# A change to a kernel

A Trainium2 kernel in raw Bass. Each change is traced through the code before it is run; then its result is given, and at the end why.

## The inputs

From the reference program:

~~~python
D_MODEL = 1024
BATCH = 1
SEQ = 256
DEPTH = 2
N_HEADS = 16
QK_NOPE_DIM = 64
QK_ROPE_DIM = 32
QK_DIM = QK_NOPE_DIM + QK_ROPE_DIM
V_HEAD_DIM = 64
Q_LORA_RANK = 384
KV_LORA_RANK = 256
ROPE_THETA = 10000.0
Q_BLOCK = 128
HYENA_WIDTH = 1024
HYENA_ORDER = 2
SHORT_CONV_WIDTH = 3
FILTER_EMB_DIM = 33
FILTER_HIDDEN = 64
DECAY_TARGET = 1e-2
FAST_DECAY_PCT = 0.3
SLOW_DECAY_PCT = 1.5
N_EXPERTS = 16
EC_CAPACITY_FACTOR = 2
EXPERT_FF = 1408
N_BRANCHES = 2
RMS_EPS = 1e-6
COL_Q = 0
COL_KV = COL_Q + Q_LORA_RANK
COL_KROPE = COL_KV + KV_LORA_RANK
COL_HYENA = COL_KROPE + QK_ROPE_DIM
COL_GATE = COL_HYENA + (HYENA_ORDER + 1) * HYENA_WIDTH
IN_COLS = COL_GATE + N_BRANCHES * D_MODEL
kernel_name = "hybrid_mla_hyena_ec_moe_encoder"
~~~

The reference program's inputs, by name, type and shape:

~~~text
x: float32 [1, 256, 1024]
norm1_w: float32 [2, 1024]
w_in: float32 [2, 1024, 5792]
q_a_norm_w: float32 [2, 384]
w_q_b: float32 [2, 384, 1536]
kv_a_norm_w: float32 [2, 256]
w_kv_b: float32 [2, 256, 2048]
q_norm_w: float32 [2, 96]
k_norm_w: float32 [2, 96]
short_conv_w: float32 [2, 3, 3072]
short_conv_b: float32 [2, 3072]
filt_w1: float32 [2, 33, 64]
filt_b1: float32 [2, 64]
filt_freq1: float32 [2, 64]
filt_w2: float32 [2, 64, 64]
filt_b2: float32 [2, 64]
filt_freq2: float32 [2, 64]
filt_w3: float32 [2, 64, 2048]
filt_skip: float32 [2, 2, 1024]
w_attn_branch: float32 [2, 1024, 1024]
w_hyena_branch: float32 [2, 1024, 1024]
w_out: float32 [2, 1024, 1024]
norm2_w: float32 [2, 1024]
router_w: float32 [2, 1024, 16]
expert_w_gate: float32 [2, 16, 1024, 1408]
expert_w_up: float32 [2, 16, 1024, 1408]
expert_w_down: float32 [2, 16, 1408, 1024]
~~~

## The kernel

This version passes the check below. Parts that the changes do not touch are left out, as marked.

~~~python
from contextlib import ExitStack
import concourse.bass as bass
from concourse import mybir
F32 = mybir.dt.float32
ALU = mybir.AluOpType
ACT = mybir.ActivationFunctionType
AX = mybir.AxisListType
ds = bass.ds
P = 128
D, S, DEPTH = 1024, 256, 2
SB, DB = S // P, D // P
NH, NOPE, ROPE, VD = 16, 64, 32, 64
# ... lines 13 to 17 left out
E, FF = 16, 1408
CAP = 2 * S // E
GROUP = P // CAP
NG = E // GROUP
CT = P // CAP
FT = FF // CT
KF = [P, P, FT - 2 * P]
NF = 384
HW = 512
EPS = 1e-6
FREE = 1
# ... lines 29 to 38 left out
C_ID, C_F, C_IF = 0, 128, 128 + SB * NF
# ... lines 40 to 42 left out
C_ONES = C_IOTA + P
C_FEAT = C_ONES + 1
C_EPS = C_FEAT + S
C_N = C_EPS + 1
# ... lines 47 to 50 left out
PI_BELOW = 3.1415925
V_N1, V_QA, V_KVA = 0, DB, DB + QB
# ... lines 53 to 60 stand in the diff
          filt12, filt3, w_gate, w_up, w_down, out):
    with ExitStack() as ctx:
        def sb(name, cols):
            return ctx.enter_context(nc.sbuf_tensor(name, [P, cols], F32))
        def sem(name):
            return ctx.enter_context(nc.semaphore(name))
        ring = sb("ring", 2 * SLOT)
        R = sb("region", 12 * 1024)
        xt = sb("x", SB * D)
        xnT_t = sb("xnT", DB * S)
        uT_t = sb("uT", 24 * S)
        aT_t = sb("attnT", DB * S)
        W = sb("work", 3072)
        cst = sb("consts", C_N)
        vec = sb("vec", V_N)
        fvec = sb("fvec", W_N)
        qkw = sb("qkw", 2 * QK)
        small = sb("small", 340)
        ps_t = ctx.enter_context(nc.psum_tensor("ps", [P, 8, 512], F32))
        def bank(b, n=512, off=0, rows=P, row0=0):
            return ps_t[row0:row0 + rows, b, off:off + n]
# ... lines 82 to 88 left out
        q_t = R[:, 0:SB * NH * QK].rearrange("p (b c) -> p b c", b=SB)
        q4 = R[:, 0:SB * NH * QK].rearrange("p (b h c) -> p b h c", b=SB, h=NH)
# ... lines 91 to 102 stand in the diff
        lat = W[:, 0:SB * LAT].rearrange("p (b c) -> p b c", b=SB)
        latT = W[:, SB * LAT:SB * LAT + 5 * S].rearrange("p (i s) -> p i s", s=S)
# ... lines 105 to 112 stand in the diff
        gm_t = W[:, 1024:2048].rearrange("p (t c) -> p t c", t=2)
        qsq = uT_t[:, 3072:6144].rearrange("p (b h c) -> p b h c", b=SB, h=NH)
# ... lines 115 to 119 left out
        o_sb = uT_t[:, 1024:2048]
        pick = uT_t[:, 2048:2304].rearrange("p (b c) -> p b c", b=SB)
# ... lines 122 to 137 stand in the diff
        ssqk = small[:, 12:76]
        rqk = small[:, 76:140]
# ... lines 140 to 146 left out
        kt = small[:, 286:288]
        hsum, hinv, hskip = small[:, 288:304], small[:, 304:320], small[:, 320:336]
# ... lines 149 to 155 stand in the diff
            a = UNIT0 + unit_slot(n) * UNIT
            return ring[:, a:a + UNIT]
        def unit8(n):
            return unit(n).rearrange("p (i c) -> p i c", i=DB)
        wkv = unit(0).rearrange("p (i c) -> p i c", i=KVB)
# ... lines 161 to 172 stand in the diff
        aff_dve affT_psum pos_dve pos_psum
# ... lines 174 to 184 stand in the diff
                    if n == 0:
                        sp.wait_ge(s["kv_psum"], (L + 1) * 8)
                    elif n < 7:
                        sp.wait_ge(s["proj_psum"], L * 24 + 4 * n)
                    elif n < 15:
                        sp.wait_ge(s["branch_psum"], L * 8 + (4 if n < 11 else 8))
                    else:
                        sp.wait_ge(s["wout_psum"], L * 4 + 2 * (n - 14))
                sp.wait_ge(s["post_dve"], L * 4 + FREE)
                sp.dma_start(vec[:, :], vecs[L]).then_inc(s["vec_in"], 16)
                sp.dma_start(qkw[:, :], qkw_in[ds(L, 1), :].to_broadcast([P, 2 * QK])).then_inc(s["qkw_in"], 16)
                sp.wait_ge(s["gate_done"], L * E + FREE)
                sp.dma_start(ring[:, 0:M2AT], w_lat[L]).then_inc(s["wlat_in"], 16)
# ... lines 198 to 206 stand in the diff
                    if n == 3:
                        sp.wait_ge(s["q_psum"], (L + 1) * 6)
                    if n >= RING:
                        unit_is_used(n - RING)
                    sp.dma_start(unit(n), units_in[L, n]).then_inc(unit_in[unit_slot(n)], 16)
                def load_gate(e):
                    sp.dma_start(wg, w_gate[L * E + e].rearrange("(i p) f -> p i f", p=P)).then_inc(s["wg_in"], 16)
                def load_up(e):
                    sp.dma_start(wu, w_up[L * E + e].rearrange("(i p) f -> p i f", p=P)).then_inc(s["wu_in"], 16)
                def load_down(e):
                    w = w_down[L * E + e].rearrange("(j f) d -> f j d", j=CT)
                    sp.dma_start(wd[:, :, 0, :], w[0:P]).then_inc(s["wd_in"], 16)
# ... lines 219 to 229 stand in the diff
                    sp.wait_ge(s["up_done"], L * E + e + FREE)
                    load_up(e)
                    sp.wait_ge(s["o_psum"], L * E + e + FREE)
                    load_down(e)
            sp.wait_ge(s["x_dve"], DEPTH * E * 4 + FREE)
            sp.dma_start(out.rearrange("a (b p) d -> p (a b) d", p=P), x3).then_inc(s["out_done"], 16)
            sp.wait_ge(s["out_done"], 16)
        @block.gpsimd
        def _(pool):
            with pool.Fori(0, DEPTH) as L:
                pool.wait_ge(s["qkw_scaled"], L + 1)
# ... lines 241 to 245 left out
        @block.tensor
# ... lines 247 to 252 stand in the diff
                pe.wait_ge(s["consts_in"], 16)
                pe.wait_ge(s["xn_ready"], L + 1)
                for b in range(4):
                    for c in range(4):
# ... lines 257 to 266 stand in the diff
                for t in range(SB):
# ... lines 268 to 275 left out
                def next_block():
# ... lines 277 to 281 left out
                    if b >= 2:
                        pe.wait_ge(s["conv_dve"], L * 24 + b - 1)
# ... lines 284 to 287 left out
                def half_block(b, k):
                    n, j = 1 + b // 4, b % 4
                    for i in range(4 * k, 4 * k + 4):
                        m = mm(bank(b % 2, S), unit8(n)[:, i, j * P:(j + 1) * P], xnT[:, i],
                               start=i == 0, stop=i == DB - 1)
# ... lines 293 to 301 stand in the diff
                    for t in range(SB):
# ... lines 303 to 305 left out
                pe.wait_ge(s["wqb_in"], 16 * (L + 1))
                pe.wait_ge(s["latT_dve"], 2 * (L + 1))
                pe.wait_ge(s["latT_act"], L + 1)
                for g in range(6):
                    t, c = g // 3, g % 3
                    if g >= 4:
                        pe.wait_ge(s["conv_dve"], L * 24 + g - 3)
# ... lines 313 to 331 left out
                for h in range(NH + 1):
# ... lines 333 to 358 left out
                    if h >= 1:
                        pe.wait_ge(s["pT_dve"], L * NH + g + 1)
                        if g % 2 == 0 and g >= 2:
                            pe.wait_ge(s["oT_act"], L * (NH // 2) + g // 2)
                        for kb in range(SB):
# ... lines 364 to 400 stand in the diff
                        pe.wait_ge(s["post_dve"], L * 4 + it - 1 + FREE)
# ... lines 402 to 431 left out
                for i in range(DB):
                    c, j = i // 4, i % 4
                    for g in range(4):
# ... lines 435 to 442 left out
                        src = (xnT, xnT, aT, uT)[g]
# ... lines 444 to 465 left out
                pe.wait_ge(s["fvec_in"], 16 * (L + 1))
                pe.wait_ge(s["xn2T_dve"], 2 * (L + 1))
                pe.wait_ge(s["xn2T_act"], 2 * (L + 1))
                for i in range(DB):
                    m = mm(bank(4, S, rows=E), fvec[:, W_RT + i * E:W_RT + (i + 1) * E], aT[:, i],
# ... lines 471 to 480 stand in the diff
                m.then_inc(s["affT_psum"], 1)
                pe.wait_ge(s["consts_in"], 16)
                pe.wait_ge(s["pos_dve"], L + 1)
# ... lines 484 to 490 stand in the diff
                    for i in range(DB):
# ... lines 492 to 495 left out
                    pe.wait_ge(s["xs_dve"], L * NG + g + 1 + FREE)
                    for q in range(GROUP):
# ... lines 498 to 515 left out
                        pe.wait_ge(s["wd_in"], 48 * n + 48)
                        pe.wait_ge(s["hT_dve"], n + 1)
                        pe.wait_ge(s["o_act"], n + FREE)
                        pe.wait_ge(s["o_dve"], n + FREE)
                        for c in range(2):
                            for b in range(3):
                                for j in range(CT):
                                    m = mm(bank(c, rows=CAP, row0=CAP * j),
# ... lines 524 to 529 stand in the diff
                            if k == 0:
                                pe.wait_ge(s["o_act"], n + 1 + FREE)
                            if k == 1:
                                pe.wait_ge(s["o_dve"], n + 1 + FREE)
# ... lines 534 to 539 stand in the diff
            def conv(L, b):
                ch = uT_block(b)
# ... lines 542 to 547 stand in the diff
            for n in ("sil_act", "o_act"):
                act.sem_inc(s[n], FREE)
            with act.Fori(0, DEPTH) as L:
                act.wait_ge(s["x_dve"], L * E * 4 + FREE)
                for t in range(SB):
                    af(W[:, t * D:(t + 1) * D], x3[:, t], ACT.Square, accum_out=n1[:, t:t + 1])
                act.drain()
                af(n1[:, 2:4], n1[:, 0:2], ACT.Sqrt, bias=eps, scale=1.0 / D).then_inc(s["norm1_rms"], 1)
                act.wait_ge(s["vec_in"], 16 * (L + 1))
                for b in (1, 3):
                    act.wait_ge(s["xnT_psum"], L * 4 + b + 1)
# ... lines 559 to 566 stand in the diff
                    af(uT_t[:, t * KSC + QR:t * KSC + QR + KVR], bank(4 + 2 * t, KVR), ACT.Square,
                       accum_out=lr[:, 2 + t:3 + t])
                act.drain()
                af(lr[:, 4:6], lr[:, 0:2], ACT.Sqrt, bias=eps, scale=1.0 / QR)
                af(lr[:, 6:8], lr[:, 2:4], ACT.Sqrt, bias=eps, scale=1.0 / KVR).then_inc(s["lat_rms"], 1)
                conv(L, 0)
                act.wait_ge(s["latT_psum"], L * 3 + 2)
# ... lines 574 to 581 stand in the diff
                    act.wait_ge(s["q_psum"], L * 6 + g + 1)
                    af(qsq_flat[:, g * 512:(g + 1) * 512], bank((3 + g) % 7), ACT.Square)
                    af(q_t[:, t, c * 512:(c + 1) * 512], bank((3 + g) % 7), ACT.Copy).then_inc(s["q_act"], 1)
                for t in range(SB):
                    act.wait_ge(s["kv_dve"], L * 8 + 4 * t + 2)
                    af(ksq[:, t], k4[:, t, :, 0:NOPE], ACT.Square).then_inc(s["ksq_act"], 1)
# ... lines 588 to 590 left out
                af(rqk[:, :], ssqk[:, :], ACT.Sqrt, bias=eps, scale=1.0 / QK).then_inc(s["qkrms_act"], 1)
# ... lines 592 to 594 left out
                for h in range(NH + 1):
                    if h < NH:
                        act.wait_ge(s["qkT_psum"], L * NH + h + 1)
                        af(qkT[0:QK, h % 2], bank(2, rows=QK), ACT.Copy).then_inc(s["qkT_act"], 1)
# ... lines 599 to 605 left out
                    if h >= 1 and h % 2 == 0:
# ... lines 607 to 627 stand in the diff
                        m = af(z_t[:, it % 2, t], bank(t), ACT.Copy)
# ... lines 629 to 631 left out
                for it in range(4):
# ... lines 633 to 636 left out
                    af(prod2[64:128, 2], prod2[0:64, 1], ACT.Copy).then_inc(s["shift_act"], 1)
                for i in range(DB):
# ... lines 639 to 641 left out
                    af(sg[:, i % 2], bank(2 * (i % 2)), ACT.Sigmoid).then_inc(s["sig_act"], 1)
# ... lines 643 to 645 left out
                act.drain()
                af(n2[:, 2:4], n2[:, 0:2], ACT.Sqrt, bias=eps, scale=1.0 / D).then_inc(s["norm2_rms"], 1)
                act.wait_ge(s["fvec_in"], 16 * (L + 1))
                for b in (1, 3):
                    act.wait_ge(s["xn2T_psum"], L * 4 + b + 1)
# ... lines 651 to 663 stand in the diff
                    act.wait_ge(s["gselT_psum"], n + 1)
# ... lines 665 to 670 stand in the diff
            recip, copy, reduce = nc.vector.reciprocal, nc.vector.tensor_copy, nc.vector.tensor_reduce
            def conv(L, b):
# ... lines 673 to 675 left out
                stt(uT[:, ch, 1:S], bank(pb, S - 1), vec[:, V_CW + ch:V_CW + ch + 1], uT[:, ch, 1:S],
                    ALU.mult, ALU.add)
# ... lines 678 to 688 stand in the diff
                ts(turns, turns, ROUND, None, ALU.subtract)
                dve.drain()
                src = a
                for part in TWO_PI_PARTS:
                    stt(rest, turns, -part, src, ALU.mult, ALU.add)
                    dve.drain()
                    src = rest
                ts(rest, rest, PI_BELOW, -PI_BELOW, ALU.min, ALU.max).then_inc(s["arg_dve"], 1)
            def rope(T, A, B, cos, sin, swap=None):
                tt(A, T, cos, ALU.mult)
                tt(B[:, :, 0], T[:, :, 1], sin, ALU.mult)
                tt(B[:, :, 1], T[:, :, 0], sin, ALU.mult)
# ... lines 701 to 706 stand in the diff
                dve.wait_ge(s["norm1_rms"], L + 1)
                recip(n1[:, 0:2], n1[:, 2:4])
                dve.drain()
# ... lines 710 to 712 left out
                dve.wait_ge(s["vec_in"], 16 * (L + 1))
                for b in (0, 2):
                    dve.wait_ge(s["xnT_psum"], L * 4 + b + 1)
# ... lines 716 to 722 stand in the diff
                recip(lr[:, 0:4], lr[:, 4:8])
                dve.drain()
# ... lines 725 to 733 left out
                dve.wait_ge(s["latT_psum"], L * 3 + 3)
# ... lines 735 to 741 stand in the diff
                krA2 = small[:, 204:268].rearrange("p (b c) -> p b c", b=SB)
                tt(krA2, kraw, kraw, ALU.mult)
                tt(kr2, kraw, qkw[:, QK + NOPE:2 * QK].unsqueeze(1).to_broadcast([P, SB, ROPE]), ALU.mult)
                dve.drain()
                reduce(kss, krA2, AX.X, ALU.add)
                dve.drain()
# ... lines 748 to 750 left out
                for g in range(8):
                    t, c = g // 4, g % 4
                    dve.wait_ge(s["kv_psum"], L * 8 + g + 1)
                    src = bank((3 + g % 6) % 7)
# ... lines 755 to 793 left out
                for h in range(NH + 1):
# ... lines 795 to 808 left out
                    if h >= 1:
                        dve.wait_ge(s["pT_psum"], L * NH + g + 1)
# ... lines 811 to 849 stand in the diff
                    tt(prod[:, 1], bank(3), sp_[1], ALU.mult)
                    tt(prod[:, 3], bank(3), sp_[0], ALU.mult)
                    tt(prod2[:, 0], bank(4), sp_[2], ALU.mult)
                    tt(prod2[:, 1], bank(4), sp_[3], ALU.mult).then_inc(s["prod_dve"], 1)
                def spectrum(it):
                    dve.drain()
# ... lines 856 to 900 left out
                dve.drain()
# ... lines 902 to 904 left out
                dve.wait_ge(s["fvec_in"], 16 * (L + 1))
                for b in (0, 2):
                    dve.wait_ge(s["xn2T_psum"], L * 4 + b + 1)
                    for i in (2 * b, 2 * b + 1):
                        m = ts(aT[:, i], bank(b, S, (i % 2) * S), fvec[:, W_N2 + i:W_N2 + i + 1], None, ALU.mult)
# ... lines 910 to 915 stand in the diff
                dve.wait_ge(s["lexp_act"], L + 1)
                recip(lmax[:, 2:4], lmax[:, 2:4])
                dve.drain()
# ... lines 919 to 924 stand in the diff
                for _ in range(CAP // 8):
                    nc.vector.max(top8, work)
                    dve.drain()
                    nc.vector.match_replace(work, top8, work, -1.0)
                    dve.drain()
                ts(picked, work, 0.0, None, ALU.is_lt)
                dve.drain()
                nc.vector.tensor_tensor_scan(rank, picked, picked, 0.0, ALU.add, ALU.max)
                dve.drain()
                tt(ptok, rank, picked, ALU.mult)
                dve.drain()
                ts(ptok, ptok, 1.0, None, ALU.subtract).then_inc(s["pos_dve"], 1)
# ... lines 937 to 943 stand in the diff
                               pos[:, t, ds(g * GROUP, GROUP)].unsqueeze(2).to_broadcast([P, GROUP, CAP]),
                               ALU.is_equal)
                    m.then_inc(s["pick_dve"], 1)
                    dve.wait_ge(s["xs_psum"], L * NG + g + 1)
# ... lines 948 to 952 left out
                    for q in range(GROUP):
# ... lines 954 to 959 left out
                        dve.wait_ge(s["sil_act"], n + 1 + FREE)
                        dve.wait_ge(s["up_done"], n + 1 + FREE)
                        tt(hid_e, sil, bank(3, FT), ALU.mult).then_inc(s["hid_dve"], 1)
                        dve.wait_ge(s["hT_psum"], n + 1)
                        copy(hT[:, 0:2 * P], bank(5, 2 * P))
                        copy(hT[0:KF[2], 2 * P:3 * P], bank(5, P, 2 * P, rows=KF[2])).then_inc(s["hT_dve"], 1)
                        dve.wait_ge(s["o_psum"], n + 1 + FREE)
                        copy(o_sb[:, 512:1024], bank(1)).then_inc(s["o_dve"], 1)
                        for k in range(4):
                            t, c = k // 2, k % 2
# ... lines 970 to 975 stand in the diff
    th = np.pi * (2 * k + 1) / NF
# ... lines 977 to 992 left out
    pos = np.arange(S, dtype=f32)
# ... lines 994 to 1002 left out
    decay = np.exp(-tau[:, None] * delta[None]).astype(f32)
    decay = np.ascontiguousarray(decay.reshape(SB, P, D).transpose(1, 0, 2))
    return c, decay
def kernel(**inputs):
# ... lines 1007 to 1010 left out
    def cols(v):
# ... lines 1012 to 1023 stand in the diff
    kv0, rope0, hy0 = QR, QR + KVR, QR + KVR + ROPE
# ... lines 1025 to 1028 left out
    def half(w, c0):
        return w[..., c0:c0 + HW].reshape(DEPTH, P, UNIT)
    w_a, w_h, w_o = k_major(a["w_attn_branch"]), k_major(a["w_hyena_branch"]), k_major(a["w_out"])
    for c in range(2):
        units += [half(w_in, hy0 + p * D + c * HW) for p in range(3)]
# ... lines 1034 to 1047 stand in the diff
    nc = bacc.Bacc("TRN2", target_bir_lowering=False, num_devices=1)
    arrays, args = {}, []
# ... lines 1050 to 1057 left out
~~~

## The check

Each version is built for the chip and then run in the instruction-level simulator with its race detector on. The run must end, and the outputs must be finite and agree with the reference within bounds. A version can fail by a data race, a semaphore race, a deadlock, NaN or inf, wrong values, a read of memory that it has not written, or a refusal by the build. The simulator fills memory that was never written with NaN and refuses most reads of bytes that still belong to an earlier tile. The race detector takes semaphore waits and drains, with what follows from them, as order. Queue order serves between TensorE's matmuls and transposes, except in the row-tile case below; on another engine it does not order a compute instruction's write after an earlier compute instruction's read, whatever the distance. It also counts as data races, when nothing orders them, two engines on one PSUM bank and 32-partition quadrant, reads included; two matmuls from different row tiles of one tiling mode into one bank and quadrant; and two Pool instructions in which different Q7 cores both read or both write the same 16 partitions, the cores being counted from each operand's start partition. A wait on an engine's compute instruction covers its earlier compute instructions. Most reads of SBUF or PSUM bytes last written under another tensor's name are refused, padding included.

## Change 1, to the kernel above

~~~diff
--- before.py
+++ after.py
@@ -53,8 +53,7 @@
 V_CW = V_KVA + KVB
 V_CB = V_CW + 3 * 24
 V_SKIP = V_CB + 24
-V_FB1 = V_SKIP + 16
-V_N = V_FB1 + 4
+V_N = V_SKIP + 16
 W_N2, W_RT = 0, DB
 W_N = DB + DB * E
 def build(nc, x_in, vecs, fvecs, qkw_in, consts_in, decay_in, w_lat, w_q_b, units_in,
@@ -91,12 +90,6 @@
         k0 = SB * NH * QK
         k4 = R[:, k0:2 * k0].rearrange("p (b h c) -> p b h c", b=SB, h=NH)
         v_t = R[:, 2 * k0:2 * k0 + SB * D].rearrange("p (b c) -> p b c", b=SB)
-        w3 = R[0:64, 8192:8192 + 2048]
-        w12 = R[0:64, 10240:10432]
-        h2T = R[0:64, 10432:10432 + S]
-        h1T = R[0:64, 10688:10688 + S]
-        rr = R[0:64, 10944:10944 + 768]
-        habs = R[:, 10688:11712]
         spec = R[:, 0:8192].rearrange("p (n b c) -> p n b c", n=2, b=4)
         z_t = R[:, 8192:10240].rearrange("p (h b c) -> p h b c", h=2, b=SB)
         prod = R[:, 10240:12288].rearrange("p (k c) -> p k c", k=4)
@@ -105,8 +98,17 @@
         p_t = W[:, 0:1024].rearrange("p (t b k) -> p t b k", t=2, b=SB)
         pT_t = W[:, 1024:2048].rearrange("p (t b k) -> p t b k", t=2, b=SB)
         qkT = W[:, 2048:3072].rearrange("p (t c) -> p t c", t=2)
+        w3 = aT_t[0:64, :]
         decay = W[:, 0:2048].rearrange("p (b c) -> p b c", b=SB)
+        w12 = W[0:64, 2048:2244]
+        w12v = W[0:64, 2240:2244]
+        rr = W[0:64, 2244:3012]
+        h1T = uT_t[0:64, 0:S]
+        h2T = uT_t[0:64, 5264:5264 + S]
         hflt = W[:, 2048:3072].rearrange("p (b c) -> p b c", b=SB)
+        habs = uT_t[:, 3904:4928]
+        spec_out = uT_t[:, 5520:5520 + HW]
+        spec_first = R[:, 8192:8192 + 3 * HW].rearrange("p (f c) -> p f c", f=3)
         yT_t = W[:, 0:1536].rearrange("p (b c) -> p b c", b=3)
         prod2 = W[:, 1536:3072].rearrange("p (b c) -> p b c", b=3)
         sg = W[:, 0:1024].rearrange("p (t c) -> p t c", t=2)
@@ -122,16 +124,17 @@
         gsel = uT_t[:, 2304:2560].rearrange("p (b c) -> p b c", b=SB)
         gselT = uT_t[:, 2560:2816]
         sil = uT_t[:, 2816:2816 + FT]
-        hid_e = uT_t[:, 3200:3200 + FT]
-        hT = uT_t[:, 3584:3584 + 3 * P]
-        lgT = uT_t[0:E, 4096:4096 + S]
-        work = uT_t[0:E, 4352:4352 + S]
-        rank = uT_t[0:E, 4608:4608 + S]
-        picked = uT_t[0:E, 4864:4864 + S]
-        ptok = uT_t[0:E, 5120:5120 + S]
-        top8 = uT_t[0:E, 5376:5384]
-        aff = uT_t[:, 5400:5400 + SB * E].rearrange("p (b e) -> p b e", b=SB)
-        pos = uT_t[:, 5440:5440 + SB * E].rearrange("p (b e) -> p b e", b=SB)
+        hid_e = uT_t[:, 3168:3168 + FT]
+        hT = uT_t[:, 3520:3520 + 3 * P]
+        lgT = uT_t[0:E, 3904:3904 + S]
+        work = uT_t[0:E, 4160:4160 + S]
+        rank = uT_t[0:E, 4416:4416 + S]
+        picked = uT_t[0:E, 4672:4672 + S]
+        ptok = uT_t[0:E, 4928:4928 + S]
+        top8 = uT_t[0:E, 5184:5192]
+        aff = uT_t[:, 5200:5200 + SB * E].rearrange("p (b e) -> p b e", b=SB)
+        pos_flat = uT_t[:, 5232:5232 + SB * E]
+        pos = pos_flat.rearrange("p (b e) -> p b e", b=SB)
         ones = cst[:, C_ONES:C_ONES + 1]
         n1 = small[:, 0:4]
         lr = small[:, 4:12]
@@ -149,7 +152,6 @@
         krB = uT_t[:, 2600:2664].rearrange("p (b t c) -> p b t c", b=SB, t=2)
         qsq_rows = uT_t[:, 3072:6144].rearrange("p (r c) -> p r c", c=QK)
         ksq_rows = aT_t[:, :].rearrange("p (r c) -> p r c", c=NOPE)
-        pos_flat = uT_t[:, 5440:5440 + SB * E]
         m1 = ring[:, 0:M2AT].rearrange("p (i c) -> p i c", i=DB)
         m2 = ring[:, M2AT:M2AT + QB * NH * QK].rearrange("p (i c) -> p i c", i=QB)
         def unit(n):
@@ -161,12 +163,13 @@
         wg = ring[:, 0:SLOT].rearrange("p (i f) -> p i f", i=DB)
         wu = ring[:, SLOT:2 * SLOT].rearrange("p (i f) -> p i f", i=DB)
         wd = R[:, :].rearrange("p (j b d) -> p j b d", j=CT, b=3)
-        names = """x_in consts_in vec_in fvec_in qkw_in filt_in decay_in wlat_in wqb_in wg_in wu_in wd_in out_done
+        spec_dram = nc.dram_tensor("spectra", (4, 3, P, HW), F32, kind="Internal").ap()
+        names = """x_in consts_in vec_in fvec_in qkw_in w12_in filt_in wlat_in wqb_in wg_in wu_in wd_in out_done
         norm1_rms xn_ready xnT_psum xnT_dve xnT_act lat_psum lat_rms lat_ready latT_psum latT_dve latT_act
         filt_psum arg_dve sin_act q_psum q_act kv_psum kv_dve ksq_act qkss_dve qkrms_act qw_pool qkw_scaled qk_ready
         proj_psum conv_act conv_dve
         qkT_psum qkT_act score_psum max_dve exp_act p_dve pT_psum pT_dve pv_psum oT_act
-        f3_psum h_dve habs_act dft_psum hsum_psum spec_dve swap_act
+        f3_psum h_dve habs_act dft_psum hsum_psum hsum_dve spec_dve spec_stored
         zT_psum z_act zf_psum prod_dve shift_act yf_dve y_psum post_dve
         gate_psum branch_psum sig_act merged_dve
         wout_psum xmid_dve norm2_rms xn2_dve xn2T_psum xn2T_dve xn2T_act lgT_psum lgT_dve lg_psum lmax_dve lexp_act
@@ -174,11 +177,15 @@
         pick_dve xs_psum xs_dve gsel_dve gselT_psum gselT_act gate_done up_done sil_act hid_dve hT_psum hT_dve
         o_psum o_act o_dve y2_psum x_dve""".split()
         s = {n: sem(n) for n in names}
+        spec_in = [sem(f"spec_in{i}") for i in range(4)]
         unit_in = [sem(f"unit_in{i}") for i in range(RING)]
         block = ctx.enter_context(nc.Block())
         @block.sync
         def _(sp):
             sp.dma_start(cst[:, :], consts_in).then_inc(s["consts_in"], 16)
+            sp.dma_start(w12, filt12[0]).then_inc(s["w12_in"], 16)
+            sp.dma_start(w3, filt3[0]).then_inc(s["filt_in"], 16)
+            sp.dma_start(decay, decay_in).then_inc(s["filt_in"], 16)
             sp.dma_start(x3, x_in.rearrange("a (b p) d -> p (a b) d", p=P)).then_inc(s["x_in"], 16)
             with sp.Fori(0, DEPTH) as L:
                 def unit_is_used(n):
@@ -198,9 +205,6 @@
                 sp.dma_start(m2, w_q_b[L].rearrange("(i p) c -> p i c", p=P)).then_inc(s["wqb_in"], 16)
                 sp.wait_ge(s["up_done"], L * E + FREE)
                 sp.dma_start(unit(0), units_in[L, 0]).then_inc(unit_in[unit_slot(0)], 16)
-                sp.wait_ge(s["o_psum"], L * E + FREE)
-                sp.dma_start(w12, filt12[L]).then_inc(s["filt_in"], 16)
-                sp.dma_start(w3, filt3[L]).then_inc(s["filt_in"], 16)
                 sp.wait_ge(s["xs_dve"], L * NG + FREE)
                 sp.dma_start(fvec[:, :], fvecs[L]).then_inc(s["fvec_in"], 16)
                 for n in range(1, NU):
@@ -219,11 +223,15 @@
                     sp.dma_start(wd[:, :, 1, :], w[P:2 * P]).then_inc(s["wd_in"], 16)
                     sp.dma_start(wd[0:KF[2], :, 2, :], w[2 * P:FT]).then_inc(s["wd_in"], 16)
                 sp.wait_ge(s["post_dve"], (L + 1) * 4 + FREE)
+                sp.dma_start(w12, filt12[L + 1]).then_inc(s["w12_in"], 16)
                 load_down(0)
                 unit_is_used(15)
                 load_gate(0)
                 unit_is_used(16)
                 load_up(0)
+                sp.wait_ge(s["lgT_psum"], L + 1)
+                sp.dma_start(w3, filt3[L + 1]).then_inc(s["filt_in"], 16)
+                sp.dma_start(decay, decay_in).then_inc(s["filt_in"], 16)
                 with sp.Fori(1, E) as e:
                     sp.wait_ge(s["gate_done"], L * E + e + FREE)
                     load_gate(e)
@@ -247,6 +255,46 @@
         def _(pe):
             mm = nc.tensor.matmul
             tp = nc.tensor.transpose
+            def hidden_layer(layer, k):
+                if k == 0:
+                    pe.wait_ge(s["w12_in"], 16 * (layer + 1))
+                    pe.wait_ge(s["consts_in"], 16)
+                    mm(bank(7, S), w12[0:33, 0:P], cst[0:33, C_FEAT:C_FEAT + S],
+                       start=True, stop=True).then_inc(s["filt_psum"], 1)
+                else:
+                    pe.wait_ge(s["sin_act"], 2 * layer + 1)
+                    mm(bank(7, S), w12[:, 64:64 + P], h1T, start=True, stop=True).then_inc(s["filt_psum"], 1)
+            def filter_time(layer, g, b):
+                pe.wait_ge(s["filt_in"], 32 * (layer + 1))
+                pe.wait_ge(s["sin_act"], 2 * layer + 2)
+                pe.wait_ge(s["consts_in"], 16)
+                cols = ds(g * HW, HW)
+                for t in range(SB):
+                    m = mm(bank(b + t), h2T[:, t * P:(t + 1) * P], w3[:, cols], start=True, stop=True)
+                m.then_inc(s["f3_psum"], 1)
+            def filter_block(f, b):
+                for t in range(SB):
+                    m = mm(bank(b), cst[:, C_F + t * NF + f * P:C_F + t * NF + (f + 1) * P],
+                           hflt[:, t], start=t == 0, stop=t == SB - 1)
+                m.then_inc(s["dft_psum"], 1)
+            def filter_sums(fit, b):
+                pe.wait_ge(s["habs_act"], fit + 1)
+                for j in range(4):
+                    for t in range(SB):
+                        m = mm(bank(b, 1, j), habs[:, t * HW + j * P:t * HW + (j + 1) * P], ones,
+                               start=t == 0, stop=t == SB - 1)
+                m.then_inc(s["hsum_psum"], 1)
+            hidden_layer(0, 0)
+            hidden_layer(0, 1)
+            for g in range(4):
+                if g >= 1:
+                    pe.wait_ge(s["hsum_dve"], g)
+                filter_time(0, g, 0)
+                pe.wait_ge(s["h_dve"], g + 1)
+                for f in range(3):
+                    filter_block(f, 2 + f)
+                filter_sums(g, 5)
+            pe.wait_ge(s["hsum_dve"], 4)
             for n in ("gate_done", "up_done", "o_psum"):
                 pe.sem_inc(s[n], FREE)
             with pe.Fori(0, DEPTH) as L:
@@ -257,10 +305,6 @@
                         i, t = 2 * b + c // 2, c % 2
                         m = tp(bank(b, P, c * P), xn[:, t, i * P:(i + 1) * P], ident)
                     m.then_inc(s["xnT_psum"], 1)
-                pe.wait_ge(s["consts_in"], 16)
-                pe.wait_ge(s["filt_in"], 32 * (L + 1))
-                mm(bank(7, S), w12[0:33, 0:P], cst[0:33, C_FEAT:C_FEAT + S],
-                   start=True, stop=True).then_inc(s["filt_psum"], 1)
                 pe.wait_ge(s["wlat_in"], 16 * (L + 1))
                 pe.wait_ge(s["xnT_dve"], 2 * (L + 1))
                 pe.wait_ge(s["xnT_act"], 2 * (L + 1))
@@ -293,9 +337,6 @@
                     return m
                 next_block()()
                 next_block()()
-                pe.wait_ge(s["consts_in"], 16)
-                pe.wait_ge(s["sin_act"], 2 * L + 1)
-                mm(bank(7, S), w12[:, 64:64 + P], h1T, start=True, stop=True).then_inc(s["filt_psum"], 1)
                 pe.wait_ge(s["lat_ready"], L + 1)
                 for i in range(5):
                     c0 = i * P if i < QB else QR + ROPE + (i - QB) * P
@@ -364,37 +405,6 @@
                             m = mm(bank(7, S, rows=VD, row0=VD * (g % 2)), v_t[:, kb, g * VD:(g + 1) * VD],
                                    pT_t[:, g % 2, kb], start=kb == 0, stop=kb == SB - 1)
                         m.then_inc(s["pv_psum"], 1)
-                pe.wait_ge(s["conv_dve"], (L + 1) * 24)
-                pe.wait_ge(s["oT_act"], (L + 1) * (NH // 2))
-                def filter_time(it):
-                    n, c = it // 2, it % 2
-                    if it == 0:
-                        pe.wait_ge(s["sin_act"], 2 * L + 2)
-                    if it >= 2:
-                        pe.wait_ge(s["h_dve"], L * 4 + it - 1)
-                    for t in range(SB):
-                        m = mm(bank(2 * (it % 2) + t), h2T[:, t * P:(t + 1) * P],
-                               w3[:, n * D + c * HW:n * D + (c + 1) * HW], start=True, stop=True)
-                    m.then_inc(s["f3_psum"], 1)
-                filter_time(0)
-                for it in range(4):
-                    if it < 3:
-                        filter_time(it + 1)
-                    pe.wait_ge(s["h_dve"], L * 4 + it + 1)
-                    if it >= 1:
-                        pe.wait_ge(s["spec_dve"], L * 16 + 4 * it)
-                    for f in range(3):
-                        for t in range(SB):
-                            m = mm(bank(5 + f), cst[:, C_F + t * NF + f * P:C_F + t * NF + (f + 1) * P],
-                                   hflt[:, t], start=t == 0, stop=t == SB - 1)
-                    m.then_inc(s["dft_psum"], 1)
-                    pe.wait_ge(s["habs_act"], L * 4 + it + 1)
-                    for j in range(4):
-                        for t in range(SB):
-                            m = mm(bank(4, 1, j), habs[:, t * HW + j * P:t * HW + (j + 1) * P], ones,
-                                   start=t == 0, stop=t == SB - 1)
-                    m.then_inc(s["hsum_psum"], 1)
-                pe.wait_ge(s["spec_dve"], (L + 1) * 16)
                 def to_spectrum(it):
                     n, c = it // 2, it % 2
                     if it >= 2:
@@ -471,10 +481,12 @@
                            start=i == 0, stop=i == DB - 1)
                 m.then_inc(s["lgT_psum"], 1)
                 pe.wait_ge(s["consts_in"], 16)
+                hidden_layer(L + 1, 0)
                 pe.wait_ge(s["lgT_dve"], L + 1)
                 for t in range(SB):
                     m = tp(bank(5, E, t * E), lgT[:, t * P:(t + 1) * P], ident[0:E, 0:E])
                 m.then_inc(s["lg_psum"], 1)
+                hidden_layer(L + 1, 1)
                 pe.wait_ge(s["aff_dve"], L + 1)
                 for t in range(SB):
                     m = tp(bank(6, P, t * P, rows=E), aff[:, t], ident)
@@ -484,7 +496,9 @@
                 for t in range(SB):
                     m = tp(bank(7, E, t * E), ptok[:, t * P:(t + 1) * P], ident[0:E, 0:E])
                 m.then_inc(s["pos_psum"], 1)
-                with pe.Fori(0, NG) as g:
+                with pe.Fori(0, 2) as order, pe.Fori(0, 2) as half:
+                    g = order * 2 + half
+                    fit = (L + 1) * 4 + g
                     pe.wait_ge(s["pick_dve"], L * NG + g + 1)
                     pe.wait_ge(s["o_act"], L * E + g * GROUP + FREE)
                     pe.wait_ge(s["o_dve"], L * E + g * GROUP + FREE)
@@ -524,6 +538,11 @@
                                            hT[0:KF[b], b * P + CAP * j:b * P + CAP * (j + 1)],
                                            wd[0:KF[b], j, b, c * 512:(c + 1) * 512], start=b == 0, stop=b == 2)
                         m.then_inc(s["o_psum"], 1)
+                        if q == 1:
+                            pe.wait_ge(s["h_dve"], fit + 1)
+                        elif q == 2:
+                            pe.wait_ge(s["hsum_dve"], fit + 1)
+                        pe.wait_ge(s["spec_dve"], fit * 3 + max(q - 1, 0))
                         pe.wait_ge(s["gselT_act"], n + 1)
                         for k in range(4):
                             t, c = k // 2, k % 2
@@ -534,6 +553,15 @@
                             pe.wait_ge(s["x_dve"], n * 4 + max(k - 1, 0) + FREE)
                             mm(bank(6 + k % 2), gselT[:, t * P:(t + 1) * P], o_sb[:, c * 512:(c + 1) * 512],
                                start=True, stop=True).then_inc(s["y2_psum"], 1)
+                        pe.wait_ge(s["x_dve"], n * 4 + 4 + FREE)
+                        if q == 0:
+                            filter_time(L + 1, g, 6)
+                        else:
+                            if q == 1:
+                                pe.wait_ge(s["h_dve"], fit + 1)
+                            filter_block(q - 1, 6)
+                        if q == 1:
+                            filter_sums(fit, 7)
         @block.scalar
         def _(act):
             af = nc.scalar.activation
@@ -542,6 +570,21 @@
                 act.wait_ge(s["proj_psum"], L * 24 + b + 1)
                 af(uT[:, ch], bank(b % 2, S), ACT.Identity, bias=vec[:, V_CB + ch:V_CB + ch + 1],
                    scale=vec[:, V_CW + 24 + ch:V_CW + 25 + ch]).then_inc(s["conv_act"], 1)
+            def sine(layer, k):
+                act.wait_ge(s["arg_dve"], 2 * layer + k + 1)
+                af((h1T, h2T)[k], rr[:, 2 * S:3 * S], ACT.Sin).then_inc(s["sin_act"], 1)
+            def magnitude(fit):
+                act.wait_ge(s["h_dve"], fit + 1)
+                af(habs, W[:, 2048:3072], ACT.Abs).then_inc(s["habs_act"], 1)
+            def store_spectrum(fit, g, f, src):
+                act.wait_ge(s["spec_dve"], fit * 3 + f + 1)
+                act.dma_start(spec_dram[g, f], src).then_inc(s["spec_stored"], 16)
+            sine(0, 0)
+            sine(0, 1)
+            for g in range(4):
+                magnitude(g)
+                for f in range(3):
+                    store_spectrum(g, g, f, spec_first[:, f])
             act.wait_ge(s["x_in"], 16)
             act.wait_ge(s["consts_in"], 16)
             eps = cst[:, C_EPS:C_EPS + 1]
@@ -559,8 +602,6 @@
                     for i in (2 * b, 2 * b + 1):
                         m = af(xnT[:, i], bank(b, S, (i % 2) * S), ACT.Copy, scale=vec[:, V_N1 + i:V_N1 + i + 1])
                     m.then_inc(s["xnT_act"], 1)
-                act.wait_ge(s["arg_dve"], 2 * L + 1)
-                af(h1T, rr[:, 2 * S:3 * S], ACT.Sin).then_inc(s["sin_act"], 1)
                 act.wait_ge(s["lat_psum"], L + 1)
                 for t in range(SB):
                     af(uT_t[:, t * KSC:t * KSC + QR], bank(3 + 2 * t, QR), ACT.Square, accum_out=lr[:, t:t + 1])
@@ -574,8 +615,6 @@
                 af(latT[:, 2], bank(3, S), ACT.Copy, scale=vec[:, V_QA + 2:V_QA + 3])
                 af(latT[:, 3], bank(3, S, S), ACT.Copy, scale=vec[:, V_KVA:V_KVA + 1]).then_inc(s["latT_act"], 1)
                 conv(L, 1)
-                act.wait_ge(s["arg_dve"], 2 * L + 2)
-                af(h2T, rr[:, 2 * S:3 * S], ACT.Sin).then_inc(s["sin_act"], 1)
                 qsq_flat = uT_t[:, 3072:6144]
                 for g in range(6):
                     t, c = g // 3, g % 3
@@ -607,21 +646,12 @@
                         g = h - 1
                         act.wait_ge(s["pv_psum"], L * NH + g + 1)
                         af(aT[:, g // 2], bank(7, S), ACT.Copy).then_inc(s["oT_act"], 1)
-                act.dma_start(decay, decay_in).then_inc(s["decay_in"], 16)
-                def abs_h(it):
-                    act.wait_ge(s["h_dve"], L * 4 + it + 1)
-                    if it >= 1:
-                        act.wait_ge(s["hsum_psum"], L * 4 + it)
-                    af(habs, W[:, 2048:3072], ACT.Abs).then_inc(s["habs_act"], 1)
-                abs_h(0)
+                act.wait_ge(s["spec_stored"], 16 * 12 * (L + 1))
                 for it in range(4):
-                    n, c = it // 2, it % 2
-                    if it < 3:
-                        abs_h(it + 1)
-                    act.wait_ge(s["spec_dve"], L * 16 + 4 * it + 1)
-                    cs = slice(c * HW, (c + 1) * HW)
-                    af(spec[0:64, n, 3, cs], spec[64:128, n, 2, cs], ACT.Copy)
-                    af(spec[64:128, n, 3, cs], spec[0:64, n, 2, cs], ACT.Copy).then_inc(s["swap_act"], 1)
+                    n, cs = it // 2, slice(it % 2 * HW, (it % 2 + 1) * HW)
+                    act.dma_start(spec[:, n, 0:3, cs], spec_dram[it].rearrange("f p c -> p f c")).then_inc(spec_in[it], 16)
+                    act.dma_start(spec[0:64, n, 3, cs], spec_dram[it, 2, 64:128]).then_inc(spec_in[it], 16)
+                    act.dma_start(spec[64:128, n, 3, cs], spec_dram[it, 2, 0:64]).then_inc(spec_in[it], 16)
                 def z_out(it):
                     act.wait_ge(s["zT_psum"], L * 4 + it + 1)
                     for t in range(SB):
@@ -651,13 +681,18 @@
                     for i in (2 * b, 2 * b + 1):
                         m = af(aT[:, i], bank(b, S, (i % 2) * S), ACT.Copy, scale=fvec[:, W_N2 + i:W_N2 + i + 1])
                     m.then_inc(s["xn2T_act"], 1)
+                sine(L + 1, 0)
                 act.wait_ge(s["lmax_dve"], L + 1)
                 for t in range(SB):
                     m = af(aff[:, t], bank(5, E, t * E), ACT.Exp, bias=lmax[:, t:t + 1],
                            accum_out=lmax[:, 2 + t:3 + t])
                 m.then_inc(s["lexp_act"], 1)
-                with act.Fori(0, E) as e:
-                    n = L * E + e
+                sine(L + 1, 1)
+                with act.Fori(0, 2) as order, act.Fori(0, 2) as half:
+                  g = order * 2 + half
+                  fit = (L + 1) * 4 + g
+                  for q in range(GROUP):
+                    n = L * E + g * GROUP + q
                     act.wait_ge(s["gate_done"], n + 1 + FREE)
                     act.wait_ge(s["hid_dve"], n + FREE)
                     af(sil, bank(2, FT), ACT.Silu).then_inc(s["sil_act"], 1)
@@ -665,6 +700,10 @@
                     af(gselT, bank(4, S), ACT.Copy).then_inc(s["gselT_act"], 1)
                     act.wait_ge(s["o_psum"], n + 1 + FREE)
                     af(o_sb[:, 0:512], bank(0), ACT.Copy).then_inc(s["o_act"], 1)
+                    if q == 0:
+                        magnitude(fit)
+                    else:
+                        store_spectrum(fit, g, q - 1, spec_out)
         @block.vector
         def _(dve):
             tt, ts, stt = nc.vector.tensor_tensor, nc.vector.tensor_scalar, nc.vector.scalar_tensor_tensor
@@ -678,11 +717,11 @@
                 dve.drain()
                 stt(uT[:, ch, 0:S - 1], bank(pb, S - 1, 1), vec[:, V_CW + 48 + ch:V_CW + 49 + ch],
                     uT[:, ch, 0:S - 1], ALU.mult, ALU.add).then_inc(s["conv_dve"], 1)
-            def sine_argument(L, k):
-                dve.wait_ge(s["filt_psum"], 2 * L + k + 1)
+            def sine_argument(layer, k):
+                dve.wait_ge(s["filt_psum"], 2 * layer + k + 1)
                 a, turns, rest = (rr[:, i * S:(i + 1) * S] for i in range(3))
-                c = V_FB1 + 2 * k
-                ts(a, bank(7, S, rows=64), vec[0:64, c:c + 1], vec[0:64, c + 1:c + 2], ALU.add, ALU.mult)
+                c = 2 * k
+                ts(a, bank(7, S, rows=64), w12v[:, c:c + 1], w12v[:, c + 1:c + 2], ALU.add, ALU.mult)
                 dve.drain()
                 ts(turns, a, 1.0 / TWO_PI, ROUND, ALU.mult, ALU.add)
                 dve.drain()
@@ -701,6 +740,27 @@
                 dve.drain()
                 tt(T[:, :, 0], A[:, :, 0], B[:, :, 0], ALU.subtract)
                 tt(T[:, :, 1], A[:, :, 1], B[:, :, 1], ALU.add)
+            def decayed(layer, fit, b, cs):
+                dve.wait_ge(s["f3_psum"], fit + 1)
+                dve.wait_ge(s["filt_in"], 32 * (layer + 1))
+                for t in range(SB):
+                    m = tt(hflt[:, t], bank(b + t), decay[:, t, cs], ALU.mult)
+                m.then_inc(s["h_dve"], 1)
+            def sums(fit, g, b):
+                dve.wait_ge(s["hsum_psum"], fit + 1)
+                copy(hsum[:, ds(g * 4, 4)], bank(b, 4))
+                recip(hinv[:, ds(g * 4, 4)], bank(b, 4)).then_inc(s["hsum_dve"], 1)
+            dve.wait_ge(s["w12_in"], 16)
+            sine_argument(0, 0)
+            sine_argument(0, 1)
+            for g in range(4):
+                decayed(0, g, 0, slice(g % 2 * HW, (g % 2 + 1) * HW))
+                for f in range(3):
+                    dve.wait_ge(s["dft_psum"], 3 * g + f + 1)
+                    if g >= 1:
+                        dve.wait_ge(s["spec_stored"], 16 * (3 * (g - 1) + f + 1))
+                    copy(spec_first[:, f], bank(2 + f)).then_inc(s["spec_dve"], 1)
+                sums(g, g, 5)
             for n in ("post_dve", "xs_dve", "x_dve", "hid_dve", "o_dve"):
                 dve.sem_inc(s[n], FREE)
             with dve.Fori(0, DEPTH) as L:
@@ -716,7 +776,6 @@
                     for i in (2 * b, 2 * b + 1):
                         m = ts(xnT[:, i], bank(b, S, (i % 2) * S), vec[:, V_N1 + i:V_N1 + i + 1], None, ALU.mult)
                     m.then_inc(s["xnT_dve"], 1)
-                sine_argument(L, 0)
                 dve.wait_ge(s["qkw_in"], 16 * (L + 1))
                 ts(qkw[:, 0:QK], qkw[:, 0:QK], QK ** -0.5, None, ALU.mult).then_inc(s["qkw_scaled"], 1)
                 dve.wait_ge(s["lat_rms"], L + 1)
@@ -735,7 +794,6 @@
                 ts(latT[:, 4], bank(4, S), vec[:, V_KVA + 1:V_KVA + 2], None, ALU.mult).then_inc(s["latT_dve"], 1)
                 conv(L, 0)
                 conv(L, 1)
-                sine_argument(L, 1)
                 dve.wait_ge(s["consts_in"], 16)
                 kraw = lat[:, :, QR:QR + ROPE]
                 kr2 = small[:, 140:204].rearrange("p (b c) -> p b c", b=SB)
@@ -811,39 +869,13 @@
                         copy(W[:, 1024 + 512 * (g % 2):1536 + 512 * (g % 2)], bank(5 + g % 2)).then_inc(s["pT_dve"], 1)
                     if h < NH:
                         conv(L, next(blocks))
-                def decayed(it):
-                    if it == 0:
-                        dve.wait_ge(s["decay_in"], 16 * (L + 1))
-                    else:
-                        dve.wait_ge(s["dft_psum"], L * 4 + it)
-                        dve.wait_ge(s["habs_act"], L * 4 + it)
-                    dve.wait_ge(s["f3_psum"], L * 4 + it + 1)
-                    c = it % 2
-                    for t in range(SB):
-                        m = tt(hflt[:, t], bank(2 * (it % 2) + t), decay[:, t, c * HW:(c + 1) * HW], ALU.mult)
-                    m.then_inc(s["h_dve"], 1)
-                decayed(0)
-                for it in range(4):
-                    n, c = it // 2, it % 2
-                    cs = slice(c * HW, (c + 1) * HW)
-                    if it < 3:
-                        decayed(it + 1)
-                    dve.wait_ge(s["dft_psum"], L * 4 + it + 1)
-                    for f in (2, 0, 1):
-                        copy(spec[:, n, f, cs], bank(5 + f)).then_inc(s["spec_dve"], 1)
-                    dve.wait_ge(s["hsum_psum"], L * 4 + it + 1)
-                    k = n * DB + 4 * c
-                    copy(hsum[:, k:k + 4], bank(4, 4)).then_inc(s["spec_dve"], 1)
-                    dve.drain()
-                    recip(hinv[:, k:k + 4], hsum[:, k:k + 4])
-                    tt(hskip[:, k:k + 4], hsum[:, k:k + 4], vec[:, V_SKIP + k:V_SKIP + k + 4], ALU.mult)
-                    dve.drain()
+                tt(hskip, hsum, vec[:, V_SKIP:V_SKIP + 2 * DB], ALU.mult)
                 def products(it):
                     n, c = it // 2, it % 2
                     cs = slice(c * HW, (c + 1) * HW)
                     dve.drain()
                     dve.wait_ge(s["zf_psum"], L * 4 + it + 1)
-                    dve.wait_ge(s["swap_act"], L * 4 + it + 1)
+                    dve.wait_ge(spec_in[it], 48 * (L + 1))
                     sp_ = [spec[:, n, f, cs] for f in range(4)]
                     tt(prod[:, 0], bank(2), sp_[0], ALU.mult)
                     tt(prod[:, 2], bank(2), sp_[1], ALU.mult)
@@ -910,6 +942,8 @@
                     m.then_inc(s["xn2T_dve"], 1)
                 dve.wait_ge(s["lgT_psum"], L + 1)
                 copy(lgT, bank(4, S, rows=E)).then_inc(s["lgT_dve"], 1)
+                dve.wait_ge(s["w12_in"], 16 * (L + 2))
+                sine_argument(L + 1, 0)
                 dve.wait_ge(s["lg_psum"], L + 1)
                 reduce(lmax[:, 0:2], bank(5, SB * E).rearrange("p (t e) -> p t e", t=SB), AX.X, ALU.max,
                        negate=True).then_inc(s["lmax_dve"], 1)
@@ -919,6 +953,7 @@
                 for t in range(SB):
                     m = ts(aff[:, t], aff[:, t], lmax[:, 2 + t:3 + t], None, ALU.mult)
                 m.then_inc(s["aff_dve"], 1)
+                sine_argument(L + 1, 1)
                 dve.wait_ge(s["affT_psum"], L + 1)
                 copy(work, bank(6, S, rows=E))
                 dve.drain()
@@ -937,7 +972,9 @@
                 dve.wait_ge(s["pos_psum"], L + 1)
                 copy(pos_flat, bank(7, SB * E))
                 dve.drain()
-                with dve.Fori(0, NG) as g:
+                with dve.Fori(0, 2) as order, dve.Fori(0, 2) as half:
+                    g = order * 2 + half
+                    fit = (L + 1) * 4 + g
                     for t in range(SB):
                         m = tt(pick[:, t].rearrange("p (q c) -> p q c", q=GROUP),
                                cst[:, C_IOTA:C_IOTA + P].rearrange("p (q c) -> p q c", q=GROUP),
@@ -970,6 +1007,14 @@
                             dve.wait_ge(s["y2_psum"], n * 4 + k + 1)
                             xc = x3[:, t, c * 512:(c + 1) * 512]
                             tt(xc, xc, bank(6 + k % 2), ALU.add).then_inc(s["x_dve"], 1)
+                        if q == 0:
+                            decayed(L + 1, fit, 6, ds(half * HW, HW))
+                        else:
+                            dve.wait_ge(s["dft_psum"], fit * 3 + q)
+                            dve.wait_ge(s["spec_stored"], (fit * 3 + q - 1) * 16)
+                            copy(spec_out, bank(6)).then_inc(s["spec_dve"], 1)
+                        if q == 1:
+                            sums(fit, g, 7)
 def constants():
     import numpy as np
     k = np.arange(NF // 2)[:, None]
@@ -1012,12 +1057,9 @@
         return v.reshape(DEPTH, -1, P).transpose(0, 2, 1)
     def k_major(w):
         return w.reshape(DEPTH, -1, P, w.shape[-1]).transpose(0, 2, 1, 3)
-    small = np.zeros((DEPTH, P, 4), np.float32)
-    for i, name in enumerate(("filt_b1", "filt_freq1", "filt_b2", "filt_freq2")):
-        small[:, 0:64, i] = a[name]
     vecs = np.concatenate([cols(a["norm1_w"]), cols(a["q_a_norm_w"]), cols(a["kv_a_norm_w"]),
                            cols(a["short_conv_w"].reshape(DEPTH, -1)), cols(a["short_conv_b"]),
-                           cols(a["filt_skip"].reshape(DEPTH, -1)), small], 2)
+                           cols(a["filt_skip"].reshape(DEPTH, -1))], 2)
     fvecs = np.concatenate([cols(a["norm2_w"]), k_major(a["router_w"]).reshape(DEPTH, P, -1)], 2)
     qkw = np.concatenate([a["q_norm_w"], a["k_norm_w"]], 1)
     w_in = k_major(a["w_in"])
@@ -1034,14 +1076,18 @@
     for c in range(2):
         units += [half(w_in, gate0 + c * HW), half(w_in, gate0 + D + c * HW), half(w_a, c * HW), half(w_h, c * HW)]
     units += [half(w_o, 0), half(w_o, HW)]
-    filt12 = np.zeros((DEPTH, 64, 192), np.float32)
+    filt12 = np.zeros((DEPTH, 64, 196), np.float32)
+    for i, name in enumerate(("filt_b1", "filt_freq1", "filt_b2", "filt_freq2")):
+        filt12[:, :, 192 + i] = a[name]
     filt12[:, 0:33, 0:64] = a["filt_w1"]
     filt12[:, :, 64:128] = a["filt_w2"]
+    filt12 = np.concatenate([filt12, filt12[:1]])
+    filt3 = np.concatenate([a["filt_w3"], a["filt_w3"][:1]])
     consts, decay = constants()
     feed = {
         "x_in": a["x"], "vecs": vecs, "fvecs": fvecs, "qkw": qkw, "consts": consts, "decay": decay,
         "w_lat": w_lat, "w_q_b": a["w_q_b"], "units": np.stack(units, 1), "filt12": filt12,
-        "filt3": a["filt_w3"],
+        "filt3": filt3,
         "w_gate": a["expert_w_gate"].reshape(DEPTH * E, D, FF), "w_up": a["expert_w_up"].reshape(DEPTH * E, D, FF),
         "w_down": a["expert_w_down"].reshape(DEPTH * E, FF, D),
     }
~~~

### Trace

1. The diff, in order.
- Layout: V_FB1 goes. w3 moves to aT_t[0:64]. w12/w12v/rr are W[2048:3012], h1T is uT_t[0:256], h2T uT_t[5264:5520], habs uT_t[3904:4928], spec_out uT_t[5520:6032] and spec_first R[8192:9728]. The routing buffers shift down.
- DRAM `spectra`. Semaphores w12_in, hsum_dve, spec_stored and spec_in[4] arrive; decay_in and swap_act go.
- SP: w12, w3 and decay are loaded once in front, then once per layer for L+1.
- PE: helpers, a prologue, hidden_layer after lgT and filter work in the expert loop on banks 6 and 7. The old filter phase goes.
- ACT: sine, magnitude, store_spectrum, then reloads of spec from DRAM.
- DVE: decayed, sums, spectrum copies, one hskip product.
- Host: filt12 is 196 wide; filt12 and filt3 gain a third row.

2. Sizes. uT_t has 24*256 = 6144 columns and spec_out ends at 6032. FT = 352, so sil is 2816:3168, hid_e 3168:3520 and hT 3520:3904. aff is 5200:5232, pos 5232:5264, h2T starts at 5264. w12 covers 2048:2244, its last four columns being w12v; rr = 2244:3012. aT_t is 2048 wide, exactly w3. The pieces fit.

3. Prologue counts. w12_in reaches 16 and hidden_layer(0,0) asks for 16. filt_in reaches 32 from w3 plus decay, and filter_time(0,..) asks for 32, the full sum. filt_psum 1 lets DVE make the argument, sin_act 1 releases the second matmul, and sin_act 2 releases h2T. hflt then overwrites w12 and rr; DVE gets there only past `f3_psum`, which follows sin_act 2 and both w12 matmuls. That overlap is ordered.

4. Prologue banks. filter_time uses banks 0 and 1, the DFT 2 to 4, the sums 5. For g=1 PE first waits `hsum_dve` 1, which DVE raises after its copies from 2, 3, 4 and its reads of bank 5. No bank is rewritten under a reader. Rewriting hflt at g=1 follows f3_psum 2, and PE had waited habs_act 1 inside filter_sums(0), so the Abs read is closed too.

5. Prologue stores. DVE for g=0 does three copies, raising spec_dve to 1, 2, 3. ACT does, per f, a wait on spec_dve and then `act.dma_start(spec_dram[g, f], src).then_inc(s["spec_stored"], 16)`. No wait on spec_stored stands between the stores, so all three can be in flight. At g=1, f=0 DVE runs `dve.wait_ge(s["spec_stored"], 16 * (3 * (g - 1) + f + 1))`, which is 16.

6. Does 16 mean that store f=0 has finished? The Trainium skill's page "DMA: Bandwidth & Descriptors" says that each engine posts its own +1 and that with two DMAs in flight on one semaphore a threshold for the first can be reached partly by the other's completions; it wants one semaphore per in-flight slot. Stores 0, 1 and 2 have 128-partition operands and share spec_stored. Some +1s from store 1 can fill the count of 16 while store 0 still reads spec_first[:,0]. Nothing makes ACT issue store 1 after store 0 has completed. At g=1, f=1 the threshold 32 has the same defect. Only 48 at f=2 is a total, and by then store (1,0) may also be adding. The later intermediate thresholds share the pattern. This is a wait that different increments can meet.

7. Could another line order store 0 before the rewrite? PE's waits, hsum_dve, h_dve and habs_act among them, hang on nothing that a store raises. ACT's magnitude(1) waits only for h_dve. No line closes it.

8. In-loop stores. spec_out is one buffer. At q=1 DVE waits (fit*3)*16, at q=2 (fit*3+1)*16, at q=3 (fit*3+2)*16: always all stores issued so far, since the next store needs the coming spec_dve. For fit=4, q=1 this is 192, all twelve prologue stores. Those waits are unambiguous.

9. Who waits for the last store of a layer, before those bytes are reused? At L=0, g=3, q=3, fit=7, the store reads uT_t[5520:6032] and takes spec_stored to 384. In layer 1 ACT writes `qsq_flat[:, g * 512:(g + 1) * 512]`: g=4 writes 5120:5632, g=5 writes 5632:6144. The only wait for 384 is `act.wait_ge(s["spec_stored"], 16 * 12 * (L + 1))`, after the attention heads. So the Square can overwrite a source that a DMA still reads. Issue on the ACT queue is not completion. A data race, but met a layer later than step 6.

10. The prologue's last three stores read R[8192:9728]; the printed q, k and v views end at R column 8192, and z_t comes after ACT's wait for 192. The hidden view lines cannot be judged.

11. Expert loop cycles. q=0: PE issues filter_time after x_dve, DVE raises h_dve, ACT habs_act. q=1: PE waits h_dve before its bank 6 use, then filter_block(0) and filter_sums into bank 7; DVE reads both. q=2: PE waits hsum_dve fit+1 and spec_dve fit*3+1. q=3: spec_dve fit*3+2. The next g's q=0 waits for (fit+1)*3. Every increment precedes its wait; no cycle appears.

12. Reloads. w3 goes over aT after lgT_psum, whose matmuls are aT's last printed readers there. w12 goes over prod2 after the layer's last post_dve. In L=1 the loads take the third host row. spec_in[it] gets 3*16 = 48 per layer and DVE waits 48*(L+1), a total. The spectra in DRAM are rewritten only after DVE passed those waits. habs covers lgT, work, rank and picked only after routing has ended.

13. Operands. Matmul outputs are at most 512 fp32; the 64-row operands start at partition 0; the swap of halves is now a DMA from DRAM. No refused form is seen.

14. Weighing. The ambiguous threshold of step 6 stands in the prologue, at DVE's first wait on spec_stored, whatever the timing. The missing wait of step 9 comes in layer 1. The forecast is a semaphore race on spec_stored; should shared counts from one queue be taken as ordered, the data race on uT_t would be met instead.

Verdict before the run: it fails with a semaphore race (chance of passing: 12 in 100).

### Result

The version failed with a semaphore race.

~~~text
SemaphoreRace: DVE (I-2934) waits for semaphore $157 spec_stored >= 16, which can be met by Activation (I-2335) (incremented it to 16) and also by Activation (I-2339) (incremented it to 48): on hardware the wait may pass after either.
~~~

## Trying a fix

Step 6 found this: DVE's wait for `spec_stored` 16 (I-2934) can be met by Activation's I-2335 or by I-2339, a later store that takes the count to 48. A repair needs totals: 48 * g before the first copy of a round. Step 9's unguarded store into layer 1 is mended too, and the unawaited last store.

~~~diff
--- before.py
+++ after.py
@@ -243,4 +243,5 @@
             sp.dma_start(out.rearrange("a (b p) d -> p (a b) d", p=P), x3).then_inc(s["out_done"], 16)
             sp.wait_ge(s["out_done"], 16)
+            sp.wait_ge(s["spec_stored"], 16 * 12 * (DEPTH + 1))
         @block.gpsimd
         def _(pool):
@@ -592,4 +593,5 @@
                 act.sem_inc(s[n], FREE)
             with act.Fori(0, DEPTH) as L:
+                act.wait_ge(s["spec_stored"], 16 * 12 * (L + 1))
                 act.wait_ge(s["x_dve"], L * E * 4 + FREE)
                 for t in range(SB):
@@ -647,5 +649,4 @@
                         act.wait_ge(s["pv_psum"], L * NH + g + 1)
                         af(aT[:, g // 2], bank(7, S), ACT.Copy).then_inc(s["oT_act"], 1)
-                act.wait_ge(s["spec_stored"], 16 * 12 * (L + 1))
                 for it in range(4):
                     n, cs = it // 2, slice(it % 2 * HW, (it % 2 + 1) * HW)
@@ -758,6 +759,6 @@
                 for f in range(3):
                     dve.wait_ge(s["dft_psum"], 3 * g + f + 1)
-                    if g >= 1:
-                        dve.wait_ge(s["spec_stored"], 16 * (3 * (g - 1) + f + 1))
+                    if g >= 1 and f == 0:
+                        dve.wait_ge(s["spec_stored"], 16 * 3 * g)
                     copy(spec_first[:, f], bank(2 + f)).then_inc(s["spec_dve"], 1)
                 sums(g, g, 5)
~~~

At 48 * g every store issued so far is counted, and the next needs a `spec_dve` increment raised after the wait. ACT's wait for 192 * (L + 1) now precedes `norm1_rms`, so ACT, DVE and PE touch uT_t only after the last store. The total at the end is 36 stores, 576, so no deadlock is expected. The remaining risk is a hidden overlap of the moved buffers with left-out lines. Chance of passing: 77 in 100.

The patched version passed the check.

The run confirms that the three waits together pass; none was tested alone, so step 9's race and the need for SP's closing wait for 576 stay unproven, and the patched version was not run on a chip. The patch cures the fault. It gives up some overlap: the first copy of a trip waits for the whole previous trip's stores, and ACT waits at the head of each layer instead of after attention. The printed lines show no further place to mend.

## Why change 1 failed

The deciding rule is from the Trainium skill's "DMA: Bandwidth & Descriptors": each SDMA engine posts its own +1, so a later DMA can help fill an earlier one's count, and that page asks for one semaphore per in-flight slot. Before the change no spectrum left SBUF: DVE copied it into `spec` and compute semaphores ordered it. A chip would be exposed too: the wait could pass while store 0 still reads its source, putting wrong values in `spectra` (not run).

The trace in hindsight. Steps 5 and 6 decided it. The result settles step 14's doubt about whether shared counts from one queue are taken as ordered. Step 6 is loose in "Only 48 at f=2 is a total": by that wait stores (1,0) and (1,1) can both have been issued, so up to 80 can be counted and 48 is no total either.

Step 9 is false in "The only wait for 384": DVE's `(fit * 3 + q - 1) * 16` at fit=8, q=1 is also 384. That wait comes later still, so the race it names stands: likely real, but not shown by a run, since the check stopped earlier. The patched version closes it, because ACT waits for `16 * 12 * (L + 1)` at the head of the layer, before `norm1_rms` and so before `qsq_flat`.

Step 10 left the hidden views of the region unjudged; the verdict did not rest on them.

To carry over. When several DMAs can be in flight on one semaphore, list the increments that can arrive before each wait passes. An increment that the wait does not count is safe when it is ordered after the wait, or after the increments that the wait counts; if it is ordered after neither, a multiple of 16 identifies no particular DMA. A threshold equal to the total of everything that can have been issued by then is one way to be safe. When the source buffer of a DMA is written again, under the same view or another, look for a completion wait before the first new write.
